# A change to a kernel

A Trainium2 kernel in raw Bass. Each change is traced through the code before it is run; then its result is given, and at the end why.

## The inputs

From the reference program:

~~~python
D_MODEL = 1024
BATCH = 1
SEQ = 1024
DEPTH = 2
CTX_LEN = 256
GRID_W = 64
N_MIXERS = 2
NA_HEADS = 16
NA_HEAD_DIM = D_MODEL // NA_HEADS
NA_WIN_ROWS = 8
NA_WIN_COLS = 16
DIFF_HEADS = 8
DIFF_HEAD_DIM = D_MODEL // (2 * DIFF_HEADS)
ROPE_THETA = 10000.0
Q_BLOCK = 128
N_EXPERTS = 16
N_GROUPS = 4
EXPERTS_PER_GROUP = N_EXPERTS // N_GROUPS
TOP_K = 2
D_EXPERT = 1024
N_MOD = 6
NORM_EPS = 1e-6
N_NA_LAYERS = (DEPTH + 1) // 2
N_DIFF_LAYERS = DEPTH // 2
kernel_name = "hybrid_natten_diffattn_grouped_moe_dit"
_drawn_inputs = setup_inputs
def setup_inputs(seed: int = 0) -> dict:
    key = jax.random.key(seed)
    ks = jax.random.split(key, 19)
    d = D_MODEL
    inv = d ** -0.5
    def normal(k, shape, std):
        return jax.random.normal(k, shape, jnp.float32) * std
    return {
        "x": normal(ks[0], (BATCH, SEQ, d), 1.0),
        "c": normal(ks[1], (BATCH, d), 1.0),
        "ctx": normal(ks[2], (BATCH, CTX_LEN, d), 1.0),
        "c_ctx": normal(ks[3], (d,), 1.0),
        "mod_w": normal(ks[4], (DEPTH, d, N_MOD * d), 0.5 * inv),
        "mod_b": normal(ks[5], (DEPTH, N_MOD * d), 0.02),
        "norm_mix": 1.0 + normal(ks[6], (DEPTH, d), 0.02),
        "norm_ffn": 1.0 + normal(ks[7], (DEPTH, d), 0.02),
        "w_qkv": normal(ks[8], (DEPTH, d, 3 * d), inv),
        "w_o": normal(ks[9], (DEPTH, d, d), inv),
        "na_rpb": normal(ks[10], (N_NA_LAYERS, NA_HEADS, 2 * NA_WIN_ROWS - 1, 2 * NA_WIN_COLS - 1), 0.1),
        "diff_lambda": normal(ks[11], (N_DIFF_LAYERS, 4, DIFF_HEAD_DIM), 0.1),
        "diff_subln": 1.0 + normal(ks[12], (N_DIFF_LAYERS, 2 * DIFF_HEAD_DIM), 0.02),
        "router_w": normal(ks[13], (d, N_EXPERTS), inv),
        "router_b": normal(ks[14], (N_EXPERTS,), 0.01),
        "expert_w_gate": normal(ks[15], (DEPTH, N_EXPERTS, d, D_EXPERT), inv),
        "expert_w_up": normal(ks[16], (DEPTH, N_EXPERTS, d, D_EXPERT), inv),
        "expert_w_down": normal(ks[17], (DEPTH, N_EXPERTS, D_EXPERT, d), D_EXPERT ** -0.5),
        "final_norm": 1.0 + normal(ks[18], (d,), 0.02),
    }
def setup_inputs(seed=0):
    import zlib
    import numpy as np
    out = dict(_drawn_inputs(seed))
    spreads = {}
    factors = {'norm_mix': 3.398, 'na_rpb': 4.908, 'diff_subln': 8.0, 'final_norm': 2.908}
    for name, (base, spread) in spreads.items():
        noise = np.random.default_rng([zlib.crc32(name.encode()), seed]).standard_normal(out[name].shape)
        drawn = base * np.exp(spread * noise) if base else spread * noise
        out[name] = jnp.asarray(drawn.astype(out[name].dtype))
    for name, factor in factors.items():
        out[name] = (out[name] * factor).astype(out[name].dtype)
    return out
~~~

## The kernel

This version passes the check below. Parts that the changes do not touch are left out, as marked.

~~~python
import math
from contextlib import ExitStack
from dataclasses import dataclass
import concourse.bass as bass
import numpy as np
from concourse import mybir
F32 = mybir.dt.float32
I32 = mybir.dt.int32
ACT = mybir.ActivationFunctionType
ALU = mybir.AluOpType
AX = mybir.AxisListType
P = 128
D = 1024
KD = D // P
SEQ, CTX = 1024, 256
LT, CT = SEQ // P, CTX // P
NT = LT + CT
NTOK = SEQ + CTX
GRID_W = 64
HALF = 512
NMOD = 6
NE, NG, EPG = 16, 4, 4
# ... lines 23 to 27 left out
WIN_ROWS, WIN_COLS = 8, 16
GRID_H = SEQ // GRID_W
BLOCK_W = P // GRID_H
NEAR = 3 * P
# ... lines 32 to 43 stand in the diff
SLOT0 = tuple([n * P for n in b] for b in BLOCKS0)
RESTS = tuple(2 * TILES[l] * P // REST[l] + NE for l in range(2))
SLOTS = tuple(SLOT0[l][FIXED] + (RESTS[l] + 1) * P for l in range(2))
NBLOCKS = tuple(n // P for n in SLOTS)
ROOM_MAX = max(max(r) for r in ROOMS)
ROOM0 = max(r[0] for r in ITEMS)
LAM_INIT = 0.8 - 0.6 * math.exp(-0.3 * (2 - 1))
C_ID, C_TRI, C_ONE, C_PERM = 0, 128, 256, 384
# ... lines 52 to 63 left out
def shape_constants():
# ... lines 65 to 73 left out
    rows = (kr[None] >= start[:, None]) & (kr[None] < start[:, None] + WIN_ROWS)
# ... lines 75 to 77 left out
    both = rows[:, None, :, None] & cols.reshape(P, 3, 1, BLOCK_W)
# ... lines 79 to 107 left out
    def __init__(self, eng, sem, base=0):
        self.eng, self.sem, self.base, self.n = eng, sem, base, 0
    def then(self, ins):
        ins.then_inc(self.sem, 1)
        self.n += 1
        self.eng.wait_ge(self.sem, self.base + self.n)
# ... lines 114 to 121 left out
def build(nc, a):
    out = a["out"]
    dram = lambda name, shape, dt=F32: nc.dram_tensor(name, shape, dt, kind="Internal").ap()
# ... lines 125 to 129 left out
    ys = dram("slot_out", [-(-max(SLOTS) // P) * P, D])
# ... lines 131 to 139 left out
    def sem(c, name):
        handle = nc.alloc_semaphore(name=unique(name))
        if name not in software:
            stage_sems.append(handle)
        return handle
    with top:
        con = sb(top, "con", [P, C_ALL])
        rows = sb(top, "rows", [P, 4, D])
# ... lines 148 to 153 left out
        ps = top.enter_context(nc.psum_tensor("ps", [P, 8 * HALF], F32))
        bank = lambda n, c0=0, c1=HALF: ps[:, n * HALF + c0:n * HALF + c1]
        ident = con[:, C_ID:C_ID + P]
# ... lines 157 to 161 left out
        QUART = 32
        UNIT = 4 * HALF
        cq = sb(top, "c_columns", [P, KD, QUART])
        def unit_rows(eng, tile, l, u, done, store):
            for q in range(4):
                flat = slice(u * UNIT + q * HALF, u * UNIT + (q + 1) * HALF)
                part = tile[q * QUART:q * QUART + 2, :]
# ... lines 169 to 250 left out
        def mix_norm(l, source, hT, wq, w_in):
            T = NT
            with ExitStack() as c:
# ... lines 254 to 269 left out
                at = lambda u, lag: 0 <= u - lag < T
# ... lines 271 to 375 left out
        def ffn_norm(l, rw, oT, wo, wo_in, wq):
# ... lines 377 to 380 left out
            with ExitStack() as c:
# ... lines 382 to 397 left out
                s_rows, s_y, s_g, s_x, s_ss, s_rstd, s_sc, s_h, s_tr, s_eva, s_evd, s_rt, s_lp, s_rw, s_ps = (sem(c, n) for n in (
# ... lines 399 to 401 left out
                s_st = [sem(c, f"h_stored{n}") for n in range(2)]
# ... lines 403 to 426 left out
                def _(pe):
                    def product(n, left, right):
                        for k in range(HK):
                            m = nc.tensor.matmul(bank(n % 3), left[:, k, :], right[:, k, :], start=k == 0, stop=k == HK - 1)
                        m.then_inc(s_y, 1)
# ... lines 432 to 463 left out
                    def transposes(t):
                        pe.wait_ge(s_h, t + 2 if t == LAST else t + 1)
                        if t >= 2:
                            pe.wait_ge(s_eva, t - 1)
                            pe.wait_ge(s_evd, t - 1)
                        for k in range(KD):
                            m = nc.tensor.transpose(bank(tbank(t) + k // 4, (k % 4) * P, (k % 4 + 1) * P), hr[:, t % 2, k * P:(k + 1) * P], ident)
                            if k % 4 == 3:
                                m.then_inc(s_tr, 1)
# ... lines 473 to 648 left out
                def _(pool):
                    def added(p, n):
                        t, side = ((2 * p, low), (2 * p, high), (2 * p + 1, high), (2 * p + 1, low))[n]
# ... lines 652 to 685 left out
        def neighbourhood(hT, oT, wo_in, wq, w_in):
            with ExitStack() as c:
# ... lines 688 to 698 left out
                T_INT, T_EDGE, T_ALL = 0, NEAR + CTX, 2 * (NEAR + CTX)
# ... lines 700 to 704 left out
                NPIECE, RING = 4 * len(UNITS), 3
                ring = oT[:, 2 * NTOK:2 * NTOK + RING * UNIT].rearrange("p (s n) -> p s n", s=RING)
# ... lines 707 to 730 left out
                N_INT, N_LAT = 6, LT
# ... lines 732 to 738 left out
                def table(i):
                    t = order[i]
                    at = T_INT if i < N_INT else T_EDGE + P if t == 0 else T_EDGE - CTX if t == LT - 1 else T_INT + NEAR
# ... lines 742 to 890 left out
                def _(pe):
# ... lines 892 to 919 left out
                    def product(g, n):
                        d = 7 * (g - STR0) + 1
                        if n == 0:
                            pe.wait_ge(s_v, g * 3)
                            pe.wait_ge(s_sw, g - STR0 + 1)
                            left, right = wq[:, 0, 0:HK, :], hT[:, 0:HK, lo]
                        elif n == 1:
                            pe.wait_ge(s_ta, 3 * (g - STR0) + 1)
                            left, right = wq[:, 0, HK:KD, :], hT[:, HK:KD, lo]
                        elif n == 2:
                            pe.wait_ge(s_td, d + 1)
                            pe.wait_ge(s_S4, 4 * (g - STR0) + 4)
                            left, right = ssum[1], tsum[1]
                        elif n == 3:
                            pe.wait_ge(s_td, d + 2)
                            left, right = ssum[0], tsum[0]
                        elif n == 4:
                            pe.wait_ge(s_td, d + 3)
                            left, right = ssum[3], hT[:, HK:KD, hi]
                        elif n == 5:
                            pe.wait_ge(s_td, d + 4)
                            left, right = ssum[2], tsum[2]
                        else:
                            pe.wait_ge(s_td, d + 6)
                            left, right = wq[:, 1, HK:KD, :], tsum[3]
                        for k in range(HK):
                            m = nc.tensor.matmul(bank(PROJ), left[:, k, :], right[:, k, :], start=k == 0, stop=k == HK - 1)
                        m.then_inc(s_pr, 1)
# ... lines 948 to 976 left out
                    def transposes(g, i, first=False):
                        n = len(near_keys(order[i]))
                        for h in range(2):
                            pe.wait_ge(s_nm, g * 2 * NS + 2 * i + h + 1)
                            for k in range(min(n, 4)):
                                m = nc.tensor.transpose(PT(h)[:, k * P:(k + 1) * P], pb[:, i % 2, h, k * P:(k + 1) * P], ident)
                            m.then_inc(s_T, 1)
                        if n > 4:
                            if not first or i:
                                pe.wait_ge(s_oT, g * NS + i)
                            for h in range(2):
                                m = nc.tensor.transpose(FIFTH[:, h, :], pb[:, i % 2, h, 4 * P:5 * P], ident)
                            m.then_inc(s_T, 1)
# ... lines 990 to 1068 left out
                def _(dve):
# ... lines 1070 to 1099 left out
                    def biased(g, i):
                        w = len(near_keys(order[i])) * P
                        if i == 0:
                            dve.wait_ge(s_tab, g * 4 + 3)
                        if i == N_INT:
                            dve.wait_ge(s_tab, g * 4 + 5)
                        for h in range(2):
                            dve.wait_ge(s_S, g * 2 * NS + 2 * i + h + 1)
                            nc.vector.tensor_tensor_reduce(out=pb[:, i % 2, h, 0:w], in0=S(h, 0, w), in1=tb[:, h, table(i)], scale=1.0, scalar=NEG,
                                                           op0=ALU.add, op1=ALU.max, accum_out=mx[:, h:h + 1]).then_inc(s_pre, 1)
                        dve.wait_ge(s_pre, g * 2 * NS + 2 * i + 2)
                        nc.vector.tensor_scalar(nmx[:, :], mx[:, :], -1.0, None, ALU.mult).then_inc(s_max, 1)
                    def normalised(g, i):
                        w = len(near_keys(order[i])) * P
                        dve.wait_ge(s_exp, g * 2 * NS + 2 * i + 2)
                        nc.vector.reciprocal(rl[:, :], ls[:, :]).then_inc(s_rl, 1)
                        dve.wait_ge(s_rl, g * NS + i + 1)
                        for h in range(2):
                            nc.vector.tensor_scalar(pb[:, i % 2, h, 0:w], pb[:, i % 2, h, 0:w], rl[:, h:h + 1], None, ALU.mult).then_inc(s_nm, 1)
# ... lines 1119 to 1137 left out
                    def group(g, par, last=False):
                        for i in range(NS):
                            output(g, i)
                            if i + 2 < NS or not last:
                                biased(g + (i + 2) // NS, (i + 2) % NS)
                                normalised(g + (i + 2) // NS, (i + 2) % NS)
# ... lines 1144 to 1146 left out
                                summed(g + 1, 1 - par, i)
                            if g * NS + i < NPIECE:
                                add_piece(g * NS + i)
# ... lines 1150 to 1159 stand in the diff
                def _(act):
                    def take(par, z, b):
                        kind, c0, w = z
# ... lines 1163 to 1219 left out
        def differential(hT, oT, wo_in, wq, w_in):
            with ExitStack() as c:
# ... lines 1222 to 1260 left out
                NM, NQK, NROT, NC = len(chunks), 5, 4, 6
# ... lines 1262 to 1386 left out
                    def transposes(g, t, r):
                        if r == 0:
                            pe.wait_ge(s_dif, g * LT + t + 1)
                        i0, i1 = rounds[r]
                        for i in range(i0, i1):
                            mm = nc.tensor.transpose(bank(TB(r), (i - i0) * P, (i - i0 + 1) * P), maps(g, t)[0][:, i * P:(i + 1) * P], ident)
                        mm.then_inc(s_T, 1)
# ... lines 1394 to 1545 left out
                def _(dve):
# ... lines 1547 to 1581 left out
                    def maxima(g, t, which=(0, 1, 2)):
                        at = (g * LT + t) * NC
# ... lines 1584 to 1662 left out
        def load_piece(sp, l, ring, p_in, e, q):
            part = lambda n: a[n].rearrange("l e d f -> (l e d) f")[bass.ds((e + l * NE) * D, D), :].rearrange("(k p) f -> p k f", p=P)
            if q < 4:
                sp.dma_start(ring[:, q, :, 0:256], part("expert_w_gate")[:, :, q * 256:(q + 1) * 256]).then_inc(p_in[q], 16)
                sp.dma_start(ring[:, q, :, 256:512], part("expert_w_up")[:, :, q * 256:(q + 1) * 256]).then_inc(p_in[q], 16)
            else:
                sp.dma_start(ring[:, q], part("expert_w_down")[:, :, (q - 4) * HALF:(q - 3) * HALF]).then_inc(p_in[q], 16)
        def experts(l, ring, p_in, token, gate, xg, s_xg):
            FB = D // P
            CM = ROOM_MAX
            F = FIRST[l]
            LASTB = BLOCKS0[l][FIXED - 1]
            NB = -(-CM // P)
            def fixed(j):
                if isinstance(j, Behind):
                    return F + j.k
                return j if isinstance(j, int) and j < F else None
# ... lines 1680 to 1685 stand in the diff
            rows_of = lambda m: [(n * P, min(m, (n + 1) * P)) for n in range(-(-m // P))]
            blocks = lambda j: rows_of(room(j))
            rounds = lambda m: KD // 2 if m <= 256 else KD
            per_round = lambda j: KD // rounds(room(j))
            by_rows = lambda j: room(j) <= P
            def before(amounts, rest):
                total = [sum(amounts[:n]) for n in range(FIXED + 1)]
                def at(j):
                    if isinstance(j, Behind):
                        return j.n * rest + (total[F + j.k] - F * rest)
                    return total[j] if isinstance(j, int) and j <= F else j * rest + (total[F] - F * rest)
# ... lines 1697 to 1704 stand in the diff
            turned = before(ahead([rounds(m) for m in ITEMS[l]], KD // 2), KD // 2)
            turned_back = lambda j: sum(0 if m <= P else KD for m in ITEMS[l][:fixed(j)])
            yrows = lambda j: sum(0 if m <= P else 2 for m in ITEMS[l][:fixed(j)])
            LAST_STEPS = 8
            with ExitStack() as c:
                idx = sb(c, "item_tokens", [P, 1], I32)
                own = sb(c, "item_gate", [P, 2, 1])
                xT = sb(c, "item_xT", [P, KD, CM])
                aT = sb(c, "item_aT", [P, FB, CM])
                sg = sb(c, "item_silu", [P, 2, CM])
                yT = sb(c, "item_yT", [P, 2, CM])
                yr = sb(c, "item_y", [P, NB, D])
                s_ix, s_own, s_part, s_xt, s_xT, s_gu, s_sg, s_a, s_y, s_yT, s_yt, s_yr, s_st, s_go = (sem(c, n) for n in (
                    "item_tokens_set", "item_gate_set", "y_part", "x_transposed", "xT_ready", "gate_up", "silu_done", "hidden_ready",
                    "down_ready", "yT_ready", "y_transposed", "y_rows", "y_stored", "waited"))
# ... lines 1720 to 1726 stand in the diff
                    flat = lambda q, r: ring[:, q, :, :].rearrange("p k f -> p (k f)")[:, r * D:(r + 1) * D]
                    pair = ((x[:, LT, :], x[:, LT + 1, :]), (yr[:, 1, :], yr[:, 2, :]), (xg[:, 1, :], xg[:, 2, :]),
                            (flat(0, 0), flat(0, 1)), (flat(0, 2), flat(0, 3)), (flat(1, 0), flat(1, 1)), (flat(1, 2), flat(1, 3)),
# ... lines 1730 to 1733 left out
                    same = aT[:, 0, P:2 * P]
                    final_row = rows[:, 1, :]
                    s_pair = [sem(c, f"y_in{n}") for n in range(LT)]
                    (s_zero, s_zs, s_nr, s_xb, s_bx, s_bxT, s_zc, s_id, s_sum, s_x, s_ss, s_rs, s_h, s_xs, s_out, s_back, s_my, s_zz,
                     s_zss, s_zo, s_fin, s_pz, s_zy) = (sem(c, n) for n in (
# ... lines 1739 to 1743 left out
                NB_ALL = NBLOCKS[l]
# ... lines 1745 to 1766 left out
                spread = 2 * T * 2 * NB_ALL
                at_blk = (yr[:, :, :].rearrange("p b d -> p (b d)")[:, 0:spread] if l == 0 else r("at_block", spread)).rearrange(
                    "p (n w b) -> p n w b", w=2, b=NB_ALL)
                blk = table[:, 0:2 * T].rearrange("p (i t) -> p i t", i=2)
                past = table[:, 2 * T:4 * T]
# ... lines 1772 to 1778 stand in the diff
                block = c.enter_context(nc.Block())
                gub = lambda j, b, w: bank((b % 2) * 2 + w, 0, room(j))
                yb = lambda j, d: bank(4 + d % 2, 0, room(j))
# ... lines 1782 to 1785 left out
                def _(dve):
                    if OLD:
                        dve.sem_inc(s_hid, 2 * OLD)
# ... lines 1789 to 1914 left out
                    def item_tables():
# ... lines 1916 to 1922 left out
                        if F < FIXED:
                            ch.then(v.tensor_copy(table[:, 64 - BEHIND:64], order[:, F:FIXED]))
                        CH_TABLE[0] = ch.n
                    def tables():
# ... lines 1927 to 1929 left out
                        ch.then(v.tensor_copy(gate[:, 0, :], GX))
                        CH_GATE[0] = ch.n
                        if l == 0:
                            ch.then(v.tensor_copy(gate[:, 1, :], GC))
# ... lines 1934 to 1939 stand in the diff
                        for r in range(KD // m):
                            dve.wait_ge(s_xt, turned(j) + r + 5)
                            nc.vector.tensor_copy(xT[:, r * m:(r + 1) * m, 0:room(j)],
                                                  xtb(r)[:, 0:m * 256 if m > 1 else room(j)].rearrange("p (k c) -> p k c", k=m)[:, :, 0:room(j)]).then_inc(s_xT, 1)
                    def gates(j, b, n, r):
                        if fixed(j) is not None:
                            return gate[0:r, n, first_block(j) + b:first_block(j) + b + 1]
                        return own[0:r, n, :]
                    def mixed_rows(j):
                        for b, (r0, r1) in enumerate(blocks(j)):
                            r = r1 - r0
                            nc.vector.tensor_scalar(yr[0:r, b, :], rows[0:r, 0, :], gates(j, b, 0, r), None, ALU.mult).then_inc(s_part, 1)
# ... lines 1952 to 1964 left out
                    def narrow_item(j):
                        if not isinstance(j, int):
                            dve.wait_ge(s_yr, j * 2)
                            nc.vector.tensor_copy(own[:, 0:1, :], gate[:, 1:2, bass.ds(first_block(j), 1)]).then_inc(s_own, 1)
                        def hidden_columns(n):
                            dve.wait_ge(s_ht, 2 * OLD + narrows(j) * 2 + n + 1)
                            nc.vector.tensor_copy(aT[:, 4 * n:4 * n + 4, 0:NARROW].rearrange("p (h i) c -> p h i c", i=2),
                                                  hidb(n).rearrange("p (i h c) -> p h i c", i=2, h=2)).then_inc(s_a, 4)
                        for n in range(2):
                            dve.wait_ge(s_sg, j * 8 + 4 * n + 4)
                            nc.vector.tensor_tensor(yT[:, n, 0:2 * P], sg[:, n, 0:2 * P], bank(2 * n, 2 * P, 4 * P), ALU.mult).then_inc(s_hid, 1)
# ... lines 1976 to 1981 left out
                        dve.wait_ge(s_st, OLD_ST + stored(j))
                        dve.wait_ge(s_y, j * 8 + 16)
                        for h in range(2):
                            part = slice(h * NARROW, (h + 1) * NARROW)
                            own_gate = gate[part, 1, first_block(j):first_block(j) + 1] if isinstance(j, int) else own[part, 0, :]
                            nc.vector.scalar_tensor_tensor(out=yr[part, 0, 0:HALF], in0=bank(4)[part], scalar=own_gate,
                                                           in1=rows[part, 0, h * HALF:(h + 1) * HALF], op0=ALU.mult, op1=ALU.mult).then_inc(s_yr, 1)
                    def last_tokens():
# ... lines 1990 to 1995 left out
                        ch.then(v.tensor_copy(at_z[:, 1:3], at_zi[:, 0:2]))
                        ch.then(v.scalar_tensor_tensor(out=at_z[:, 3:4], in0=at_z[:, 1:2], scalar=float(GRID_W - BLOCK_W), in1=at_z[:, 0:1],
                                                       op0=ALU.mult, op1=ALU.add))
# ... lines 1999 to 2004 stand in the diff
                            nc.vector.tensor_copy(xT[:, 2 * r:2 * r + 2, NARROW:NARROW + ITEMS[l][F]],
                                                  xtb(r)[:, 0:512].rearrange("p (k c) -> p k c", k=2)[:, :, 0:ITEMS[l][F]]).then_inc(s_bxT, 1)
# ... lines 2007 to 2009 left out
                    def last_item(z):
                        def product(b):
                            dve.wait_ge(s_sg, z * 8 + b + 1)
                            nc.vector.tensor_tensor(aT[:, b, 0:P], sg[:, b % 2, 0:P], bank((b % 2) * 2 + 1, 0, P), ALU.mult).then_inc(s_a, 1)
# ... lines 2014 to 2025 left out
                        def gated_rows(h):
                            dve.wait_ge(s_st, OLD_ST + stored(z))
                            dve.wait_ge(s_y, z * 8 + 4 * h + 12)
                            cols = slice(h * HALF, (h + 1) * HALF)
                            nc.vector.scalar_tensor_tensor(out=yr[:, 0, cols], in0=bank(4 + h), scalar=gate[:, 0, LASTB:LASTB + 1],
                                                           in1=rows[:, 0, cols], op0=ALU.mult, op1=ALU.mult).then_inc(s_yr, 1)
# ... lines 2032 to 2055 left out
                        for h in range(2):
                            cols = slice(h * HALF, (h + 1) * HALF)
# ... lines 2058 to 2061 left out
                        dve.wait_ge(s_rs, 2 * LT + 2)
                        nc.vector.scalar_tensor_tensor(out=zrow, in0=zrow, scalar=rstd[:, LT:LT + 1], in1=final_row,
                                                       op0=ALU.mult, op1=ALU.mult).then_inc(s_zo, 1)
# ... lines 2065 to 2070 stand in the diff
                            nc.vector.tensor_copy(own[:, 0:2 - l, :], gate[:, 0:2 - l, bass.ds(first_block(j), 1)]).then_inc(s_own, 1)
                        for b in range(FB):
                            if isinstance(j, int) and j == 0:
# ... lines 2074 to 2080 left out
                            dve.wait_ge(s_sg, j * 8 + b + 1)
                            nc.vector.tensor_tensor(aT[:, b, 0:C], sg[:, b % 2, 0:C], gub(j, b, 1), ALU.mult).then_inc(s_a, 1)
                        take_x(j + 1)
# ... lines 2084 to 2091 left out
                        if not isinstance(j, int) or j:
                            dve.wait_ge(s_st, OLD_ST + stored(j))
                        if l == 0:
                            mixed_rows(j)
                        for h in range(2):
                            if by_rows(j):
                                dve.wait_ge(s_y, j * 8 + 4 * h + 12)
# ... lines 2099 to 2173 left out
                def _(pool):
# ... lines 2175 to 2190 left out
                    if l == 1:
                        for b, (r0, r1) in enumerate(rows_of(ITEMS[l][F])):
                            at = BLOCKS0[l][F] + b
# ... lines 2194 to 2244 left out
                def _(pe):
# ... lines 2246 to 2272 left out
                    def transposes(j, behind_narrow=False):
                        pe.wait_ge(s_xg, moved(j + 1))
                        if not isinstance(j, int):
                            pe.sem_inc(s_pg, 1)
                        m = per_round(j)
                        if (not isinstance(j, int) or j) and not behind_narrow:
                            pe.wait_ge(s_a, j * 8 - 1)
                        if (not isinstance(j, int) or j > 1) and not behind_narrow:
                            pe.wait_ge(s_yr, j * 2 - 2)
                        head = isinstance(j, int) and j == 0
                        for first in range(0, KD // m, 4):
                            for b, (r0, r1) in enumerate(blocks(j)):
                                for r in range(first, first + 4):
                                    if r >= 4 and b == 0:
                                        pe.wait_ge(s_xT, turned(j) + r - 3)
                                    for k in range(r * m, (r + 1) * m):
                                        o = (k % m) * 256
                                        t = nc.tensor.transpose(xtb(r, head)[:, o + r0:o + r1], xg[0:r1 - r0, b, k * P:(k + 1) * P],
                                                                ident[0:r1 - r0, 0:r1 - r0])
                                    if b == len(blocks(j)) - 1:
                                        t.then_inc(s_xt, 1)
                    def hidden(j, n):
                        pe.wait_ge(s_hid, 2 * OLD + narrows(j) * 2 + n + 1)
                        for i in range(2):
                            m = nc.tensor.transpose(hidb(n)[:, i * P:(i + 1) * P], yT[:, n, i * P:(i + 1) * P], ident)
                        m.then_inc(s_ht, 1)
                    def narrow_item(j):
                        side = lambda h: slice(h * NARROW, (h + 1) * NARROW)
                        pe.wait_ge(s_xT, turned(j + 1))
                        for n in range(2):
                            for h in range(2):
                                pe.wait_ge(p_in[2 * n + h], j * 32 + 32)
                            for k in range(KD):
                                for h in range(2):
                                    m = nc.tensor.matmul(bank(2 * n)[side(h)], xT[:, k, 0:NARROW], ring[:, 2 * n + h, k, :],
                                                         start=k == 0, stop=k == KD - 1)
                                    if k == KD - 1:
                                        m.then_inc(s_gu, 2)
                        pe.wait_ge(s_yr, j * 2)
                        hidden(j, 0)
                        transposes(j + 1, behind_narrow=True)
                        hidden(j, 1)
                        pe.wait_ge(s_a, j * 8 + 8)
                        for h in range(2):
                            pe.wait_ge(p_in[4 + h], j * 16 + 16)
                        for f in range(FB):
                            for h in range(2):
                                m = nc.tensor.matmul(bank(4)[side(h)], aT[:, f, 0:NARROW], ring[:, 4 + h, f, :],
# ... lines 2321 to 2326 stand in the diff
                            pe.wait_ge(s_xT, turned(F) + r + 1)
                            for b, (r0, r1) in enumerate(rows_of(ITEMS[l][F])):
                                for k in (2 * r, 2 * r + 1):
                                    o = (k % 2) * 256
                                    m = nc.tensor.transpose(xtb(r)[:, o + r0:o + r1], xg[0:r1 - r0, 1 + b, k * P:(k + 1) * P],
                                                            ident[0:r1 - r0, 0:r1 - r0])
                            m.then_inc(s_bx, 1)
                    def last_along():
                        pe.wait_ge(s_zc, 3)
                        nc.tensor.matmul(bank(2, 0, P), at_z[:, 0:1].to_broadcast([P, P]), ident, start=True, stop=True).then_inc(s_id, 1)
                    def last_item(z):
                        pe.wait_ge(s_xT, turned(z + 1))
                        for b in range(FB):
                            if b % 2 == 0:
                                pe.wait_ge(p_in[b // 2], z * 32 + 32)
                            if b >= 2:
                                pe.wait_ge(s_a, z * 8 + b - 1)
# ... lines 2344 to 2347 left out
                            m.then_inc(s_gu, 1)
                        pe.wait_ge(s_yr, z * 2)
                        pe.wait_ge(s_a, z * 8 + 8)
                        for h in range(2):
                            pe.wait_ge(p_in[4 + h], z * 16 + 16)
                            for f in range(FB):
                                m = nc.tensor.matmul(bank(4 + h), aT[:, f, 0:P], ring[:, 4 + h, f, :], start=f == 0, stop=f == FB - 1)
                            m.then_inc(s_y, 4)
                        pe.wait_ge(s_zc, LAST_STEPS)
                        for h in range(2):
                            pe.wait_ge(s_yr, z * 2 + h + 1)
                            nc.tensor.matmul(bank(6 + h), same, yr[:, 0, h * HALF:(h + 1) * HALF], start=True, stop=True).then_inc(s_my, 1)
# ... lines 2360 to 2365 stand in the diff
                            if b % 2 == 0:
                                pe.wait_ge(p_in[b // 2], j * 32 + 32)
                            if b >= 2:
                                pe.wait_ge(s_a, j * 8 + b - 1)
                            if b == 1 and fixed(j) and fixed(j) != F and len(rows_of(ITEMS[l][fixed(j) - 1])) > 2:
                                pe.wait_ge(s_yr, j * 2)
                            for w in range(2):
                                for k in range(KD):
                                    m = nc.tensor.matmul(gub(j, b, w), ring[:, b // 2, k, w * 256 + (b % 2) * P:w * 256 + (b % 2 + 1) * P],
                                                         xT[:, k, x0(j):x0(j) + C], start=k == 0, stop=k == KD - 1)
                            m.then_inc(s_gu, 1)
                            if isinstance(j, int) and j == 0:
                                if b == 3:
                                    inverted()
# ... lines 2380 to 2388 stand in the diff
                        if l == 1 and isinstance(j, int) and j == F - 1:
                            behind_transposes()
                        def back(d):
                            pe.wait_ge(s_yT, turned_back(j) + d + 1)
                            if d == 0:
                                pe.wait_ge(s_xT, turned(j + 2))
                                if l == 1 and isinstance(j, int) and j == F - 1:
                                    pe.wait_ge(s_bxT, 4)
                            if d == 4:
                                pe.wait_ge(s_yr, j * 2 + 1)
# ... lines 2399 to 2403 left out
                        pe.wait_ge(s_a, j * 8 + 8)
                        if not isinstance(j, int) or j:
                            pe.wait_ge(s_yr, j * 2)
                        if final(j):
                            last_along()
                        if by_rows(j):
                            for h in range(2):
                                pe.wait_ge(p_in[4 + h], j * 16 + 16)
# ... lines 2412 to 2414 left out
                                m.then_inc(s_y, 4)
# ... lines 2416 to 2418 left out
                        for d in range(KD):
# ... lines 2420 to 2424 left out
                            m.then_inc(s_y, 1)
# ... lines 2426 to 2439 left out
                def _(act):
                    nc.scalar.activation(sc[:, :], bank(7, 0, W), ACT.Sigmoid).then_inc(s_sig, 1)
                    if OLD:
                        act.sem_inc(s_st, OLD_ST)
                    def narrow_item(j):
                        for n in range(2):
                            act.wait_ge(s_gu, j * 8 + 4 * n + 12)
                            nc.scalar.activation(sg[:, n, 0:2 * P], bank(2 * n, 0, 2 * P), ACT.Silu).then_inc(s_sg, 4)
                        act.wait_ge(s_yr, j * 2 + 2)
# ... lines 2449 to 2457 stand in the diff
                            nc.scalar.activation(sg[:, b % 2, 0:C], gub(j, b, 0), ACT.Silu).then_inc(s_sg, 1)
                        for d in range(0 if by_rows(j) else KD):
                            act.wait_ge(s_y, j * 8 + d + 9)
                            nc.scalar.activation(yT[:, d % 2, 0:C], yb(j, d), ACT.Copy).then_inc(s_yT, 1)
                        act.wait_ge(s_yr, j * 2 + 2)
                        for b, (r0, r1) in enumerate(blocks(j)):
                            act.dma_start(ys[bass.ds(slot(j) + r0, r1 - r0), :], yr[0:r1 - r0, b, :]).then_inc(s_st, 16)
                    m = per_round(0)
                    for q in range(KD // m):
                        act.wait_ge(s_xt, q + 5)
                        nc.scalar.activation(xT[:, q * m:(q + 1) * m, 0:room(0)],
                                             xtb(q, True)[:, 0:m * 256 if m > 1 else room(0)].rearrange("p (k c) -> p k c", k=m)[:, :, 0:room(0)], ACT.Copy).then_inc(s_xT, 1)
# ... lines 2470 to 2476 left out
                    if l == 1:
# ... lines 2478 to 2480 left out
                        def silu(b):
                            act.wait_ge(s_gu, end * 8 + b + 9)
                            nc.scalar.activation(sg[:, b % 2, 0:P], bank((b % 2) * 2, 0, P), ACT.Silu).then_inc(s_sg, 1)
# ... lines 2484 to 2494 left out
                    act.wait_ge(s_st, OLD_ST + stored(end))
# ... lines 2496 to 2498 left out
        s_xin = [sem(top, f"x_in{n}") for n in range(len(X_LOADS))]
# ... lines 2500 to 2506 left out
        for l in range(2):
            with ExitStack() as c:
                hT = sb(c, "hT", [P, KD, NTOK])
                wq = sb(c, "w_group", [P, 3, KD, P])
                w_in = [sem(c, f"w_group_in{n}") for n in range(3)]
                mix_norm(l, "combine" if l else None, hT, wq, w_in)
                oT = sb(c, "oT", [P, KD * NTOK])
                wo_in = sem(c, "wo_in")
                (neighbourhood if l == 0 else differential)(hT, oT, wo_in, wq, w_in)
                rw = sb(c, "router_w", [P, KD, 2 * NE])
                ffn_norm(l, rw, oT, hT, wo_in, wq)
            with ExitStack() as c:
# ... lines 2519 to 2525 stand in the diff
            if l == 0:
                nc.all_engine_barrier()
# ... lines 2528 to 2551 left out
~~~

## The check

Each version is built for the chip and then run in the instruction-level simulator with its race detector on. The run must end, and the outputs must be finite and agree with the reference within bounds. A version can fail by a data race, a semaphore race, a deadlock, NaN or inf, wrong values, a read of memory that it has not written, or a refusal by the build. The simulator fills memory that was never written with NaN and refuses most reads of bytes that still belong to an earlier tile. The race detector takes semaphore waits and drains, with what follows from them, as order. Queue order serves between TensorE's matmuls and transposes, except in the row-tile case below; on another engine it does not order a compute instruction's write after an earlier compute instruction's read, whatever the distance. It also counts as data races, when nothing orders them, two engines on one PSUM bank and 32-partition quadrant, reads included; two matmuls from different row tiles of one tiling mode into one bank and quadrant; and two Pool instructions in which different Q7 cores both read or both write the same 16 partitions, the cores being counted from each operand's start partition. A wait on an engine's compute instruction covers its earlier compute instructions. Most reads of SBUF or PSUM bytes last written under another tensor's name are refused, padding included.

## Change 1, to the kernel above

~~~diff
--- before.py
+++ after.py
@@ -32,12 +32,13 @@
 DROWS = 2 * GRID_H - 1
 TILES = (NT, LT)
 ROOMS = ((144, 320, 296, 232, 200, 160, 152, 144, 144, 144, 136, 128, 128, 128, 128),
-         (144, 272, 224, 208, 200, 168, 144, 128, 128, 128, 128, 128, 128, 64, 64))
+         (144, 272, 224, 208, 200, 168, 144, 128, 128, 96, 96, 96, 96, 64, 64))
 NARROW = 64
+MIDDLE = 96
 FIXED = NE - 1
-FIRST = (FIXED, 6)
+FIRST = (FIXED, 7)
 REST = (P, NARROW)
-RANKS = (tuple(range(FIXED)), (0, 1, 13, 2, 14, *range(3, 13)))
+RANKS = (tuple(range(FIXED)), (0, 12, 1, 13, 2, 14, 3, 4, 9, 5, 10, 6, 11, 7, 8))
 BEHIND = FIXED - FIRST[1]
 ITEMS = tuple(tuple(r[n] for n in o) for r, o in zip(ROOMS, RANKS))
 BLOCKS0 = tuple([sum(-(-m // P) for m in r[:n]) for n in range(NE)] for r in ITEMS)
@@ -1150,10 +1151,11 @@
                     dve.sem_inc(s_td, 1)
                     for n in range(NQK, LATE):
                         take_values(0, 0, n, ahead_bank[n], ahead[n])
-                    for i in range(2):
-                        biased(0, i)
-                        normalised(0, i)
+                    biased(0, 0)
+                    normalised(0, 0)
+                    biased(0, 1)
                     take_values(0, 0, LATE, ahead_bank[LATE], ahead[LATE])
+                    normalised(0, 1)
                     for g in range(GROUPS):
                         group(g, g % 2, last=g == GROUPS - 1)
                 @block.scalar
@@ -1680,6 +1682,8 @@
             room = lambda j: REST[l] if fixed(j) is None else ITEMS[l][fixed(j)]
             slot = lambda j: j * P + (SLOT0[l][FIXED] - F * P) if fixed(j) is None else SLOT0[l][fixed(j)]
             narrow = lambda j: room(j) == NARROW
+            middle = lambda j: room(j) == MIDDLE
+            STORES = {NARROW: 2, MIDDLE: 6}
             final = lambda j: isinstance(j, Behind) and j.k == BEHIND - 2
             x0 = lambda j: NARROW if isinstance(j, Behind) and j.k == 0 else 0
             first_block = lambda j: j + (BLOCKS0[l][FIXED] - F) if fixed(j) is None else BLOCKS0[l][fixed(j)]
@@ -1697,8 +1701,9 @@
                 return at
             ahead = lambda amounts, rest: [rest if n == F else m for n, m in enumerate(amounts)]
             moved = before(ahead([16 * len(rows_of(m)) for m in ITEMS[l]], 16), 16)
-            stored = before([16 * (2 if m == NARROW else len(rows_of(m))) for m in ITEMS[l]], 32 if REST[l] == NARROW else 16)
-            narrows = before([int(m == NARROW) for m in ITEMS[l]], int(REST[l] == NARROW))
+            stored = before([16 * STORES.get(m, len(rows_of(m))) for m in ITEMS[l]], 32 if REST[l] == NARROW else 16)
+            narrows = before([int(m in (NARROW, MIDDLE)) for m in ITEMS[l]], int(REST[l] == NARROW))
+            middles = lambda j: sum(m == MIDDLE for m in ITEMS[l][:fixed(j)])
             OLD = F if REST[l] == NARROW else 0
             OLD_ST = 32 * OLD
             halves = before([2 * len(rows_of(m)) for m in ITEMS[l]], 2)
@@ -1720,7 +1725,13 @@
                 if l == 0:
                     s_cols = sem(c, "next_norm_columns")
                 s_hid, s_ht, s_pg = sem(c, "hidden_rows"), sem(c, "hidden_transposed"), sem(c, "rows_waited")
+                s_gq, s_sq, s_hq = sem(c, "part_gate_up"), sem(c, "quarter_silu"), sem(c, "quarter_hidden")
                 hidb = lambda n: bank((3, 5)[n], 0, 2 * P)
+                hidq = lambda n: bank((3, 5)[n], 2 * P, 3 * P)
+                quarter = lambda q: slice(q * QUART, (q + 1) * QUART)
+                gateq = lambda n, w: bank(1, (2 * n + w) * P, (2 * n + w + 1) * P)
+                siluq = lambda n: aT[:, n, P:2 * P]
+                prodq = lambda n: aT[:, 2 + n, P:2 * P]
                 if l == 1:
                     at_z = rows[:, 2, HALF:HALF + 4]
                     at_zi = slots[:, LT:NT, :].rearrange("p t i -> p (t i)")
@@ -1772,7 +1783,7 @@
                 s_sig, s_ch, s_cnt, s_pos, s_tok, s_inv, s_idx, s_inv0, s_idx0, s_twice = (sem(c, n) for n in (
                     "rt_sigmoid", "rt_chain", "rt_counted", "rt_ranked", "rt_tok_in", "rt_slots_inverted", "rt_tokens_taken",
                     "rt_first_inverted", "rt_first_taken", "rt_gates_twice"))
-                TWICE = bank(7, 0, NB_ALL)
+                TWICE, FOURFOLD = bank(7, 0, NB_ALL), bank(7, NB_ALL, 2 * NB_ALL)
                 GX, TOK, GC = bank(5, 0, NB_ALL), bank(5, NB_ALL, 2 * NB_ALL), bank(4, 0, NB_ALL)
                 bc = lambda ap, shape: ap.to_broadcast(shape)
                 CH_OH, CH_BLK, CH_GATE, CH_FIRST, CH_END, CH_TABLE = [0], [0, 0], [0], [0, 0], [0], [0]
@@ -1934,6 +1945,7 @@
                         else:
                             dve.wait_ge(s_twice, 1)
                             ch.then(v.tensor_copy(gate[:, 1, :], TWICE))
+                            ch.then(v.tensor_copy(gate[:, 2, :], FOURFOLD))
                         CH_END[0] = ch.n
                     def take_x(j):
                         m = per_round(j)
@@ -1999,6 +2011,36 @@
                         ch.then(v.scalar_tensor_tensor(out=at_z[:, 3:4], in0=at_z[:, 2:3], scalar=float(BLOCK_W - GRID_W * GRID_H), in1=at_z[:, 3:4],
                                                        op0=ALU.mult, op1=ALU.add))
                         ch.then(v.tensor_copy(at_zi[:, 2:3], at_z[:, 3:4]))
+                    def middle_item(j):
+                        m = 2 * middles(j)
+                        def product(n):
+                            dve.wait_ge(s_sg, j * 8 + 4 * n + 4)
+                            nc.vector.tensor_tensor(yT[:, n, 0:2 * P], sg[:, n, 0:2 * P], bank(2 * n, 2 * P, 4 * P), ALU.mult).then_inc(s_hid, 1)
+                        def quarter_product(n):
+                            dve.wait_ge(s_sq, m + n + 1)
+                            nc.vector.tensor_tensor(prodq(n), siluq(n), gateq(n, 1), ALU.mult).then_inc(s_hq, 1)
+                        def hidden_columns(n):
+                            dve.wait_ge(s_ht, 2 * OLD + narrows(j) * 2 + n + 1)
+                            nc.vector.tensor_copy(aT[:, 4 * n:4 * n + 4, NARROW:MIDDLE], hidq(n).rearrange("p (f c) -> p f c", f=4))
+                            nc.vector.tensor_copy(aT[:, 4 * n:4 * n + 4, 0:NARROW].rearrange("p (h i) c -> p h i c", i=2),
+                                                  hidb(n).rearrange("p (i h c) -> p h i c", i=2, h=2)).then_inc(s_a, 4)
+                        product(0)
+                        quarter_product(0)
+                        quarter_product(1)
+                        hidden_columns(0)
+                        product(1)
+                        take_x(j + 1)
+                        hidden_columns(1)
+                        dve.wait_ge(s_st, OLD_ST + stored(j))
+                        dve.wait_ge(s_y, j * 8 + 16)
+                        at = slice(first_block(j), first_block(j) + 1)
+                        for q in range(4):
+                            nc.vector.scalar_tensor_tensor(out=yr[quarter(q), 1, 0:2 * P], in0=bank(5, 0, 2 * P)[quarter(q)], scalar=gate[quarter(q), 2, at],
+                                                           in1=rows[quarter(q), 0, q * 2 * P:(q + 1) * 2 * P], op0=ALU.mult, op1=ALU.mult)
+                        for h in range(2):
+                            part = slice(h * NARROW, (h + 1) * NARROW)
+                            nc.vector.scalar_tensor_tensor(out=yr[part, 0, 0:HALF], in0=bank(4)[part], scalar=gate[part, 1, at],
+                                                           in1=rows[part, 0, h * HALF:(h + 1) * HALF], op0=ALU.mult, op1=ALU.mult).then_inc(s_yr, 1)
                     def behind_columns():
                         for r in range(4):
                             dve.wait_ge(s_bx, r + 1)
@@ -2065,6 +2107,8 @@
                     def item(j):
                         if narrow(j):
                             return narrow_item(j)
+                        if middle(j):
+                            return middle_item(j)
                         C = room(j)
                         if fixed(j) is None:
                             dve.wait_ge(s_yr, j * 2)
@@ -2321,6 +2365,54 @@
                                                      start=f == 0, stop=f == FB - 1)
                                 if f == FB - 1:
                                     m.then_inc(s_y, 4)
+                    def middle_item(j):
+                        m = 2 * middles(j)
+                        side = lambda h: slice(h * NARROW, (h + 1) * NARROW)
+                        def halves_of(n):
+                            for k in range(KD):
+                                for h in range(2):
+                                    i = nc.tensor.matmul(bank(2 * n)[side(h)], xT[:, k, 0:NARROW], ring[:, 2 * n + h, k, :],
+                                                         start=k == 0, stop=k == KD - 1)
+                            return i
+                        def quarters_of(n):
+                            for k in range(KD):
+                                for q in range(4):
+                                    w = ring[:, 2 * n + q // 2, k, :].rearrange("p (w f) -> p w f", w=2)[:, :, (q % 2) * P:(q % 2 + 1) * P]
+                                    i = nc.tensor.matmul(bank(1, 2 * n * P, 2 * (n + 1) * P)[quarter(q)], xT[:, k, NARROW:MIDDLE], w,
+                                                         start=k == 0, stop=k == KD - 1)
+                            return i
+                        def hidden_of(n):
+                            pe.wait_ge(s_hid, 2 * OLD + narrows(j) * 2 + n + 1)
+                            pe.wait_ge(s_hq, m + n + 1)
+                            for i in range(2):
+                                nc.tensor.transpose(hidb(n)[:, i * P:(i + 1) * P], yT[:, n, i * P:(i + 1) * P], ident)
+                            nc.tensor.transpose(hidq(n), prodq(n), ident).then_inc(s_ht, 1)
+                        pe.wait_ge(s_xT, turned(j + 1))
+                        for n in range(2):
+                            for h in range(2):
+                                pe.wait_ge(p_in[2 * n + h], j * 32 + 32)
+                            if n == 0:
+                                halves_of(0).then_inc(s_gq, 1)
+                                quarters_of(0).then_inc(s_gu, 4)
+                            else:
+                                quarters_of(1).then_inc(s_gq, 1)
+                                halves_of(1).then_inc(s_gu, 4)
+                        pe.wait_ge(s_yr, j * 2)
+                        hidden_of(0)
+                        pe.wait_ge(s_hq, m + 2)
+                        transposes(j + 1, behind_narrow=True)
+                        hidden_of(1)
+                        pe.wait_ge(s_a, j * 8 + 8)
+                        for h in range(2):
+                            pe.wait_ge(p_in[4 + h], j * 16 + 16)
+                        for f in range(FB):
+                            for h in range(2):
+                                nc.tensor.matmul(bank(4)[side(h)], aT[:, f, 0:NARROW], ring[:, 4 + h, f, :], start=f == 0, stop=f == FB - 1)
+                        for f in range(FB):
+                            for q in range(4):
+                                i = nc.tensor.matmul(bank(5, 0, 2 * P)[quarter(q)], aT[:, f, NARROW:MIDDLE],
+                                                     ring[:, 4 + q // 2, f, (q % 2) * 2 * P:(q % 2 + 1) * 2 * P], start=f == 0, stop=f == FB - 1)
+                        i.then_inc(s_y, 8)
                     def behind_transposes():
                         pe.wait_ge(s_xb, 16 * len(rows_of(ITEMS[l][F])))
                         for r in range(4):
@@ -2360,6 +2452,8 @@
                     def item(j):
                         if narrow(j):
                             return narrow_item(j)
+                        if middle(j):
+                            return middle_item(j)
                         C = room(j)
                         pe.wait_ge(s_xT, turned(j + 1))
                         for b in range(FB):
@@ -2380,9 +2474,10 @@
                                 elif b == 5 and l == 1:
                                     pe.wait_ge(s_ch, CH_GATE[0])
                                     for h in range(2):
-                                        m = nc.tensor.matmul(TWICE[h * NARROW:(h + 1) * NARROW, :], ident[:, 0:NARROW], gate[:, 0, :], start=True, stop=True)
-                                        if h:
-                                            m.then_inc(s_twice, 1)
+                                        nc.tensor.matmul(TWICE[h * NARROW:(h + 1) * NARROW, :], ident[:, 0:NARROW], gate[:, 0, :], start=True, stop=True)
+                                    for q in range(4):
+                                        m = nc.tensor.matmul(FOURFOLD[quarter(q), :], ident[:, NARROW:MIDDLE], gate[:, 0, :], start=True, stop=True)
+                                    m.then_inc(s_twice, 1)
                         if isinstance(j, int) and j == 0:
                             pe.wait_ge(s_ch, CH_END[0])
                         transposes(j + 1)
@@ -2449,9 +2544,32 @@
                         for h in range(2):
                             act.dma_start(ys[bass.ds(slot(j), NARROW), h * HALF:(h + 1) * HALF],
                                           yr[h * NARROW:(h + 1) * NARROW, 0, 0:HALF]).then_inc(s_st, 16)
+                    def middle_item(j):
+                        m = 2 * middles(j)
+                        def silu_half(n):
+                            nc.scalar.activation(sg[:, n, 0:2 * P], bank(2 * n, 0, 2 * P), ACT.Silu).then_inc(s_sg, 4)
+                        def silu_quarters(n):
+                            nc.scalar.activation(siluq(n), gateq(n, 0), ACT.Silu).then_inc(s_sq, 1)
+                        act.wait_ge(s_gq, m + 1)
+                        silu_half(0)
+                        act.wait_ge(s_gu, j * 8 + 12)
+                        silu_quarters(0)
+                        act.wait_ge(s_gq, m + 2)
+                        silu_quarters(1)
+                        act.wait_ge(s_gu, j * 8 + 16)
+                        silu_half(1)
+                        act.wait_ge(s_yr, j * 2 + 2)
+                        for h in range(2):
+                            act.dma_start(ys[bass.ds(slot(j), NARROW), h * HALF:(h + 1) * HALF],
+                                          yr[h * NARROW:(h + 1) * NARROW, 0, 0:HALF]).then_inc(s_st, 16)
+                        for q in range(4):
+                            act.dma_start(ys[bass.ds(slot(j) + NARROW, QUART), q * 2 * P:(q + 1) * 2 * P],
+                                          yr[quarter(q), 1, 0:2 * P]).then_inc(s_st, 16)
                     def item(j):
                         if narrow(j):
                             return narrow_item(j)
+                        if middle(j):
+                            return middle_item(j)
                         C = room(j)
                         for b in range(FB):
                             act.wait_ge(s_gu, j * 8 + b + 9)
@@ -2519,7 +2637,7 @@
                 ring = sb(c, "expert_ring", [P, 6, KD, HALF])
                 p_in = [sem(c, f"piece_in{n}") for n in range(6)]
                 token = sb(c, "slot_tokens", [P, NBLOCKS[l]], I32)
-                gate = rows[:, 2, 0:2 * NBLOCKS[l]].rearrange("p (v n) -> p v n", v=2)
+                gate = rows[:, 2, 0:(2 + l) * NBLOCKS[l]].rearrange("p (v n) -> p v n", v=2 + l)
                 xg = sb(c, "gathered", [P, -(-ROOM_MAX // P), D])
                 s_xg = sem(c, "x_gathered")
                 experts(l, ring, p_in, token, gate, xg, s_xg)
~~~

### Trace

1. The diff, hunk by hunk:
- Constants: layer-1 ROOMS get four 96s, `MIDDLE = 96`, FIRST[1] = 7, new RANKS[1].
- Neighbourhood vector stream: `take_values(0, 0, LATE, ...)` moves between `biased(0, 1)` and `normalised(0, 1)`.
- `middle`, `STORES`, `stored`, `narrows`, `middles`: counts.
- New semaphores s_gq, s_sq, s_hq; new views hidq (banks 3 and 5), gateq (bank 1), siluq and prodq (aT columns 128 to 255).
- FOURFOLD in bank 7, `gate[:, 2, :]`.
- `middle_item` on VectorE, TensorE and ScalarE; dispatch in each `item`.
- The gate view grows to three planes in layer 1.

2. Item table. ITEMS[1] = 144, 96, 272, 64, 224, 64, 208, then 200, 96, 168, 96, 144, 96, 128, 128. F = 7, BEHIND = 8, and `final` is k = 6 (128). Middle items are fixed indices 1, 8, 10, 12. Blocks: seven items above 128 take 15, the other eight take 8, so 23; RESTS[1] = 2*8*128/64 + 16 = 48; NBLOCKS[1] = 23 + 49 = 72, as before the change. `behind_columns` writes xT columns 64 to 263, within CM = 320.

3. Gate planes. 3*72 = 216 columns of rows[:, 2]; `at_z` begins at 512, so those two do not meet. Other tenants of rows[:, 2] are in lines left out. `FOURFOLD[quarter(q), :]` takes ident[:, 64:96], so each quadrant gets the gates of rows 64 to 95, M = 32, K = 128. It spans bank 7, columns 72 to 143. VectorE copies it after `s_twice`, now incremented by the last of the six matmuls, and CH_END is set after the new copy. The write precedes the read.

4. Counts of a middle item. s_gu: `quarters_of(0).then_inc(s_gu, 4)` and `halves_of(1).then_inc(s_gu, 4)`, 8 in all; ScalarE waits j*8+12 and j*8+16, matching the narrow item's offset. s_sg: two of 4. s_a: two of 4. s_y: 8, waited at j*8+16. s_yr: 2. s_st: two plus four stores, 96, equal to 16*6. s_gq, s_sq and s_hq each gain 2 per item, and m = 2*middles(j) gives 0, 2, 4, 6. For a Behind item `fixed(j)` is F + k, so `middles` is a plain number; the repeated items are narrow. No count is off.

5. Does any of these waits close a cycle? TensorE after its products waits s_hid and s_hq m+1. VectorE reaches them through product(0), quarter_product(0) and quarter_product(1), which need only ScalarE. `hidden_columns(0)` needs s_ht from `hidden_of(0)`. `transposes(j + 1)` for 272 has eight rounds and waits s_xT from round 4 on; VectorE reaches `take_x` after product(1), which needs s_sg only. The order runs through.

6. Values. quarters_of(n) puts piece 2n + q//2, half q%2, in quadrant q, gate columns first and up second, so gateq(n, 0) and gateq(n, 1) are right. After transposing, hidq column q*32 + c is hidden block 4n + q, which agrees with `rearrange("p (f c) -> p f c", f=4)`. The down product gives quadrant q the output columns q*256 onwards, and the stores use the same offsets. `start` at k = 0 clears bits per bank and quadrant; quarters_of(0) is finished in issue order before quarters_of(1) starts, so no open sum is lost.

7. Bank 1, run by hand for the first middle item, j = 1, m = 0. TensorE issues:
- n = 0: `halves_of(0).then_inc(s_gq, 1)` in bank 0, then `quarters_of(0).then_inc(s_gu, 4)` in bank 1, columns 0 to 255, all four quadrants. s_gu reaches 20.
- n = 1: waits on p_in[2] and p_in[3] only, then `quarters_of(1).then_inc(s_gq, 1)` in bank 1, columns 256 to 511, all four quadrants.

ScalarE: s_gq >= 1, `silu_half(0)`; s_gu >= 20, `silu_quarters(0)`, which reads gateq(0, 0) = bank 1, columns 0 to 127, on 128 partitions; only then s_gq >= 2.

Is there anything that holds quarters_of(1) until silu_quarters(0) is done? TensorE's first wait on a consumer of bank 1 is s_hq in `hidden_of(0)`, after both product rounds. The p_in waits concern weight loads; they say nothing about s_sq. In the other direction, ScalarE's wait of s_gu 20 is met by quarters_of(0) and precedes its wait of s_gq 2. So the read and the 32 matmuls are unordered in both directions. Disjoint columns do not help: the Trainium skill's page on PSUM says a collision goes by bank and 32-partition quadrant, whatever the addresses.

8. A second pair in the same bank. VectorE `quarter_product(0)` waits s_sq m+1 and reads gateq(0, 1), bank 1 columns 128 to 255. ScalarE after that increment waits s_gq m+2 and runs `silu_quarters(1)`, reading columns 256 to 383. Neither waits for the other, and reads against reads are counted. `quarter_product(0)` can also meet quarters_of(1).

9. Could the full bank be guarded as in the narrow item? There n = 0 uses bank 0 and n = 1 uses bank 2, and ScalarE reads a bank only after its last product, VectorE only after s_sg. The middle item's halves keep that form, and halves_of(0) and halves_of(1) do not meet their readers. Only the quarters share one bank across n = 0 and n = 1.

10. Banks 3 and 5. hidq shares the bank with hidb, and both are written before s_ht and read after it. The down product in bank 5 waits s_a j*8+8, incremented by the copy after the hidq(1) copy, so it is ordered. Where xtb lies is in a line left out.

11. aT scratch. siluq is written after s_gu or s_gq from this item's TensorE products, thus after the previous item's down product read aT. prodq is read under s_hq. siluq and prodq occupy separate k planes at columns 128 to 255, apart from the hidden columns 0 to 95.

12. Operand rules. scalar_tensor_tensor on each quadrant has one PSUM input, and its SBUF row, gate and output start in the same quadrant. The moving operand of quarters_of is [P, 2, 128] against an output of 256 columns; the counts agree, and the Trainium skill does not say whether the builder wants equal shapes. Size 256 fits one bank.

13. Neighbourhood move. `take_values` for LATE now runs before `normalised(0, 1)`. The bodies of `take_values` and the TensorE order are left out. Nothing printed makes the LATE product depend on s_nm 4; taking it earlier could stall only if it did.

14. Weighing. The bank 1 overlap in step 7 rests entirely on printed lines, occurs in each of four middle items, and is unordered on every schedule, with step 8 as a second instance. A refusal of the three-dimensional moving operand or a stall from step 13 would come earlier but has no supporting line. The forecast is a data race on PSUM bank 1 between TensorE's `quarters_of(1)` and ScalarE's `silu_quarters(0)`.

Verdict before the run: it fails with a data race (chance of passing: 4 in 100).

### Result

The version failed with a data race.

~~~text
PsumBankConflict: PSUM bank conflict (core 0): Activation READ(ps) and the earlier PE WRITE(ps) both use PSUM bank 1, partitions 0-31, and nothing orders them: the earlier instruction is PE instruction #9963 and engine Activation is only synchronized with PE instructions through #9954.
Prior Instruction I-22226 :  PE Matmult out=[dt.float32@ps_set+768:[[4096, 32], [1, 256]]] in=[dt.float32@expert_ring_2_set+9216:[[24576, 128], [256, 2], [1, 128]], dt.float32@item_xT_2_set+704:[[2560, 128], [1, 32]]] start_tensor_calc=False stop_tensor_calc=False tile_size=(128, 32) tile_position=(0, 0) 
Current Instruction I-25266 : ACT Activation wait:S[gate_up_2]>=20 out=[dt.float32@item_aT_2_set+128:[[2560, 128], [1, 128]]] in=[dt.float32@ps_set+512:[[4096, 128], [1, 128]], 0, 1, 0] func=ActivationFunctionType.Silu  update:S[quarter_silu_2]++1
~~~

## Trying a fix

Steps 7 and 8 found this: I-22226 is PE's `quarters_of(1)`, `ps` column 768, while I-25266 is `silu_quarters(0)`, column 512, synchronized only through PE #9954, not #9963. A second bank separates the two rounds; bank 3 requires both quarter products before `hidden_of(0)`.

~~~diff
--- before.py
+++ after.py
@@ -1730,5 +1730,5 @@
                 hidq = lambda n: bank((3, 5)[n], 2 * P, 3 * P)
                 quarter = lambda q: slice(q * QUART, (q + 1) * QUART)
-                gateq = lambda n, w: bank(1, (2 * n + w) * P, (2 * n + w + 1) * P)
+                gateq = lambda n, w: bank((1, 3)[n], w * P, (w + 1) * P)
                 siluq = lambda n: aT[:, n, P:2 * P]
                 prodq = lambda n: aT[:, 2 + n, P:2 * P]
@@ -2379,10 +2379,10 @@
                                 for q in range(4):
                                     w = ring[:, 2 * n + q // 2, k, :].rearrange("p (w f) -> p w f", w=2)[:, :, (q % 2) * P:(q % 2 + 1) * P]
-                                    i = nc.tensor.matmul(bank(1, 2 * n * P, 2 * (n + 1) * P)[quarter(q)], xT[:, k, NARROW:MIDDLE], w,
+                                    i = nc.tensor.matmul(bank((1, 3)[n], 0, 2 * P)[quarter(q)], xT[:, k, NARROW:MIDDLE], w,
                                                          start=k == 0, stop=k == KD - 1)
                             return i
                         def hidden_of(n):
                             pe.wait_ge(s_hid, 2 * OLD + narrows(j) * 2 + n + 1)
-                            pe.wait_ge(s_hq, m + n + 1)
+                            pe.wait_ge(s_hq, m + 2)
                             for i in range(2):
                                 nc.tensor.transpose(hidb(n)[:, i * P:(i + 1) * P], yT[:, n, i * P:(i + 1) * P], ident)
~~~

Each quarter round then has its own bank, read by ScalarE and afterwards by VectorE. `quarter_product(1)` precedes VectorE's first `s_ht` wait, so waiting for `m + 2` closes no cycle and frees bank 3 for `hidb(0)`. The counts stay the same. The main risk is a hidden fault in left-out lines, such as the loads that reuse `yr[:, 1, :]`, which the middle item at index 12 now stores from. Chance of passing: 73 in 100.

The patched version passed the check.

The run confirms that the quarter rounds in banks 1 and 3 leave no conflict the check reports, and that the stall and hidden faults weighed in the forecast did not appear; it was not run on a chip. The patch cures the fault. It gives up one overlap: `hidden_of(0)` can no longer run beside `quarter_product(1)`, which sharing bank 3 requires. The separate `pe.wait_ge(s_hq, m + 2)` before `transposes` is now redundant. No run tested either hunk alone. That no left-out user of bank 3 meets the moved round rests on the pass, since lines such as the place of `xtb` are not printed.

## Why change 1 failed

The deciding rule is from the Trainium skill's page on PSUM: two engines may not use one bank and quadrant at once, whatever the columns. Before the change the narrow item put its rounds in banks 0 and 2, and the wide item returned to a pair of banks only behind its `s_a` wait. On a chip, overlapping accesses would raise `PSUM_COLLISION` and mostly give the reader wrong data. Not run on a chip.

The trace in hindsight. The forecast was right, and steps 7 and 8 hold. The pair of step 8, `quarter_product(0)` against `silu_quarters(1)`, follows from the printed waits but was not reported; in the patched version those reads lie in banks 1 and 3, so it is gone. The pass settles for the check the doubts of step 12 (the moving operand of three dimensions) and step 13 (the moved `take_values`, which stands unchanged). Steps 3, 10 and 13 rested partly on left-out lines: other tenants of rows[:, 2], the place of `xtb`, and the body of `take_values`.

To carry over. When a change packs two rounds of matmul output into disjoint columns of one PSUM bank and the same quadrants, check that every reader of the first round is ordered against the second round's writes. Either those writes wait for the reader, or the reader waits for the last of them. Check also that two engines reading different rounds are ordered. If a round is moved to another bank, check that bank's next writer waits for the moved round's readers too.
